# A change to a kernel

A Trainium2 kernel in raw Bass. Each change is traced through the code before it is run; then its result is given, and at the end why.

## The inputs

From the reference program:

~~~python
D_MODEL = 1024
BATCH = 1
SEQ = 128
DEPTH = 1
DEC_BATCH = 1
DEC_SEQ = 512
PAST_LEN = 128
F32 = jnp.float32
GRID_W = 64
D_MIX = 512
A_HEADS = 8
A_HD = 64
A_LORA_W = 64
A_LORA_A = 64
A_LORA_G = 128
B_HEADS = 8
B_HD = 64
WIN_R = 8
WIN_C = 16
C_GROUP = 16
C_GROUPS = D_MIX // C_GROUP
C_STATE = 64
N_EXPERTS = 64
TOP_K = 8
N_GROUPS = 8
TOPK_GROUPS = 4
D_EXPERT = 128
D_SHARED = 128
ROUTED_SCALE = 2.5
LN_EPS = 1e-5
GN_EPS = 64e-5
NEG = -1e30
Q_BLOCK = 128
DN_ALPHA = (2 * DEPTH) ** 0.25
DN_BETA = (8 * DEPTH) ** -0.25
A_COLS = 3 * D_MIX + 2 * A_LORA_W + 2 * A_LORA_A + A_LORA_G
IN_COLS = A_COLS + 3 * D_MIX + D_MIX + 3 * D_MODEL
kernel_name = 'hybrid_rwkv7_natten_s5_moe_diffusion_step'
~~~

The reference program's inputs, by name, type and shape:

~~~text
x_prompt: float32 [1, 128, 1024]
x_sample: float32 [1, 512, 1024]
c: float32 [1, 1024]
cache_na_k: float32 [1, 1, 8, 128, 64]
cache_na_v: float32 [1, 1, 8, 128, 64]
state_rwkv: float32 [1, 1, 2, 8, 64, 64]
state_s5_re: float32 [1, 1, 2, 32, 64]
state_s5_im: float32 [1, 1, 2, 32, 64]
c_ctx: float32 [1024]
w_ada: float32 [1, 1024, 6144]
b_ada: float32 [1, 6144]
w_in: float32 [1, 1024, 7040]
rwkv_mu: float32 [1, 1920]
rwkv_w0: float32 [1, 2, 512]
rwkv_w2: float32 [1, 2, 64, 512]
rwkv_a0: float32 [1, 2, 512]
rwkv_a2: float32 [1, 2, 64, 512]
rwkv_g2: float32 [1, 128, 512]
rwkv_kk: float32 [1, 512]
rwkv_ka: float32 [1, 512]
rwkv_rk: float32 [1, 512]
rwkv_gn_g: float32 [1, 512]
rwkv_gn_b: float32 [1, 512]
na_rpb: float32 [1, 8, 15, 31]
s5_a_re: float32 [1, 2, 32, 64]
s5_a_im: float32 [1, 2, 32, 64]
s5_log_dt: float32 [1, 2, 32]
s5_b_re: float32 [1, 32, 64, 16]
s5_b_im: float32 [1, 32, 64, 16]
s5_c_re: float32 [1, 32, 16, 64]
s5_c_im: float32 [1, 32, 16, 64]
s5_d: float32 [1, 512]
s5_w_glu: float32 [1, 512, 512]
s5_b_glu: float32 [1, 512]
w_branch: float32 [1, 3, 512, 1024]
w_out: float32 [1, 1024, 1024]
ln1_g: float32 [1, 1024]
ln1_b: float32 [1, 1024]
router_w: float32 [1, 1024, 64]
router_bias: float32 [1, 64]
exp_w_gate: float32 [1, 64, 1024, 128]
exp_w_up: float32 [1, 64, 1024, 128]
exp_w_down: float32 [1, 64, 128, 1024]
sh_w_gate: float32 [1, 1024, 128]
sh_w_up: float32 [1, 1024, 128]
sh_w_down: float32 [1, 128, 1024]
ln2_g: float32 [1, 1024]
ln2_b: float32 [1, 1024]
~~~

## The kernel

This version passes the check below. Parts that the changes do not touch are left out, as marked.

~~~python
import itertools
from contextlib import ExitStack
import concourse.bass as bass
from concourse import mybir
from concourse.alu_op_type import AluOpType as ALU
F32 = mybir.dt.float32
F32R = mybir.dt.float32r
I32 = mybir.dt.int32
U32 = mybir.dt.uint32
ACT = mybir.ActivationFunctionType
AX = mybir.AxisListType
ds = bass.ds
P = 128
D = 1024
# ... lines 15 to 19 left out
MT = MIX // P
HEADS, HD = 8, 64
# ... lines 22 to 24 left out
GRID_W, WIN_C, WIN_R = 64, 16, 8
# ... lines 26 to 42 left out
    def __init__(self, eng, sem, base=0):
        self.eng, self.sem, self.base, self.n = eng, sem, base, 0
# ... lines 45 to 92 left out
def s5_cmul(eng, link, out_re, out_im, xr, xi, yr, yi, t, negate_im=False):
# ... lines 94 to 106 left out
def front_phase(nc, m, a):
    with ExitStack() as ctx:
        def sb(name, shape, dt=F32):
            return ctx.enter_context(nc.sbuf_tensor(name, shape, dt))
        def pb(name, shape):
            return ctx.enter_context(nc.psum_tensor(name, shape, F32))
# ... lines 113 to 128 left out
        def s5b(name, shape):
            return s5c.enter_context(nc.sbuf_tensor(name, shape, F32))
# ... lines 131 to 139 left out
        rows = s5b("s5_rows", [P, P])
# ... lines 141 to 211 left out
        with nc.Block() as block:
# ... lines 213 to 377 left out
            def _(pe):
                mm, turn = nc.tensor.matmul, nc.tensor.transpose
# ... lines 380 to 662 left out
            def _(dve):
# ... lines 664 to 696 left out
                def power(lo, n, by):
                    for i in range(n):
                        fr, fi, xr, xi = pw[:, 0, by - 1], pw[:, 1, by - 1], pw[:, 0, i], pw[:, 1, i]
# ... lines 700 to 773 left out
                def masked(d, j4):
                    i = 4 * d + j4
                    mk = msk[:, d].rearrange("p t h -> p (t h)").unsqueeze(1).to_broadcast([P, 4, P])
# ... lines 777 to 781 left out
                    for e in range(2):
                        o = tt[:, 8 * j4 + e:8 * j4 + 8:2, :]
                        x = px[e][:].rearrange("p (j q) -> p j q", j=4)
                        if d == 0:
                            V.tensor_tensor(o, x, mk, ALU.mult).then_inc(m.s_t_sb, 1)
# ... lines 787 to 870 left out
                V.tensor_tensor(cm[:].rearrange("p (j c) -> p j c", c=2), ps_ad[:, 32:96].rearrange("p (j c) -> p j c", c=2),
                                m.pcol[:, b0 + 16:b0 + 48].unsqueeze(2).to_broadcast([P, ADA_LATE, 2]), ALU.add).then_inc(m.s_cm, 1)
# ... lines 873 to 875 left out
def s5_scan(nc, m, a):
    NSL = 2 * NC
    with ExitStack() as ctx:
        def sb(name, shape):
            return ctx.enter_context(nc.sbuf_tensor(name, shape, F32))
# ... lines 881 to 890 left out
        def pb(name, shape):
            return ctx.enter_context(nc.psum_tensor(name, shape, F32))
# ... lines 893 to 907 left out
        with nc.Block() as block:
# ... lines 909 to 967 left out
            def _(act):
                for n in range(8):
                    act.wait_ge(m.s_ut_mm, n + 1)
                    by_group = ut[0:NC, n // 2].rearrange("c (g s h) -> c s g h", g=8, s=CH)[:, 4 * (n % 2):4 * (n % 2) + 4]
                    nc.scalar.activation(by_group, ps_u[0:NC, n % 2].rearrange("c s (g h) -> c s g h", g=8),
                                         ACT.Identity).then_inc(m.s_ut_sb, 1)
                for n in range(8):
                    act.wait_ge(m.s_u_mm, n + 1)
                    nc.scalar.activation(u_sb[:, 4 * n:4 * n + 4, :], ps_u[:, n % 2, :, 0:NC], ACT.Identity).then_inc(m.s_u_sb, 1)
                for n in range(16):
                    c, d, j4 = n // 8, n // 4 % 2, n % 4
                    act.wait_ge(m.s_zz_mm, n + 1)
                    nc.scalar.activation(zz[:, c, 4 * j4:4 * j4 + 4, d * NC:(d + 1) * NC], ps_z[:, n % 4, :, 0:NC],
                                         ACT.Identity).then_inc(m.s_zz_sb, 1)
# ... lines 982 to 1020 left out
        with nc.Block() as block:
# ... lines 1022 to 1109 left out
            def _(act):
                def evict(j4):
                    act.wait_ge(m.s_y5_mm, 2 * j4 + 2)
                    nc.scalar.activation(by_token(j4, 1), y_out(j4, 1), ACT.Identity).then_inc(m.s_wt_sb, 1)
# ... lines 1114 to 1138 left out
def rwkv_phase(nc, m, a):
    with ExitStack() as ctx:
        def sb(name, shape):
            return ctx.enter_context(nc.sbuf_tensor(name, shape, F32))
# ... lines 1143 to 1207 left out
def attention_lane(nc, m, a, ctx):
# ... lines 1209 to 1211 left out
    def sb(name, shape):
        return ctx.enter_context(nc.sbuf_tensor(name, shape, F32))
# ... lines 1214 to 1243 left out
    def sp_lane(sp):
# ... lines 1245 to 1267 left out
        for i in range(NT + 1):
            yield
            if i:
                sp.wait_ge(m.n_yz, i)
                t = slice((i - 1) * P, i * P)
# ... lines 1273 to 1275 left out
    def pool_lane(pool):
# ... lines 1277 to 1280 left out
        for h in heads():
            for o in range(HSLOTS):
                if h + 1 < HEADS and o == 6:
                    pool.wait_ge(m.n_rev, 16 * (h + 2))
                    lo = rev[:, :, WIN_C:GRID_W]
                    nc.gpsimd.affine_select(out=lo, in_=lo, compare_op=ALU.is_ge, fill=NEG, base=WIN_C // 2 + GRID_W - WIN_C - 1,
# ... lines 1287 to 1292 left out
    def pe_lane(pe):
# ... lines 1294 to 1303 left out
        for h in range(HEADS):
            q, hr = h // 2, slice((h % 2) * HD, (h % 2 + 1) * HD)
            b, hc = q % 2, slice((h % 2) * HD, (h % 2 + 1) * HD)
# ... lines 1307 to 1345 left out
        V = nc.vector
# ... lines 1347 to 1388 left out
    def act_lane(act):
        A = nc.scalar.activation
        for o in range(HSLOTS):
            yield
        def out(h, i):
# ... lines 1394 to 1396 left out
            A(y_tok[:, i, h * HD:(h + 1) * HD], ps_y[:, P:P + HD], ACT.Identity, scale=rinv[:]).then_inc(m.n_o, 1)
        for h in range(HEADS):
            for i in range(NT):
# ... lines 1400 to 1404 left out
                sl = slice(0, TS + P) if i < QT else slice(TS, TS + P)
                A(p_sb[:, sl], s_sb[:, sl], ACT.Exp, bias=nmax[:], accum_out=rsum[:]).then_inc(m.n_ex, 1)
                yield
                if i < QT:
# ... lines 1409 to 1411 left out
                    A(pT[:, 0:TS], ps_x[:], ACT.Identity).then_inc(m.n_pA, 1)
# ... lines 1413 to 1415 left out
    return sp_lane, pool_lane, pe_lane, dve_lane, act_lane
def rwkv_units(nc, m, a):
# ... lines 1418 to 1423 stand in the diff
        sig, kd, bd, r_in, kk = (sb(x, [P, MT, P]) for x in ("ru_sig", "ru_kd", "ru_bd", "ru_r", "ru_kk"))
        rh, ah = (sb(x, [P, 2, MT, P]) for x in ("rc_r", "rc_a"))
        kh, bh, rkd = (sb(x, [P, MT, P]) for x in ("rc_k", "rc_b", "rc_rkd"))
        cs, dm, dp = (sb(x, [P, MT, P]) for x in ("rc_cs", "rc_dm", "rc_dp"))
        ex = sb("rc_ex", [P, 3, MT, P])
# ... lines 1429 to 1437 stand in the diff
        ys, yq = sb("rc_ys", [P, HEADS, HD]), sb("rc_yq", [P, HEADS, HD])
        mv = sb("rc_mv", [P, 4, HEADS])
        banks = ctx.enter_context(nc.psum_tensor("ps_c", [P, 4, MT, P], F32))
# ... lines 1441 to 1451 stand in the diff
        g_sp, g_pe, g_act = gate_lane(nc, m, a, ctx)
        t_sp, t_pool, t_pe, t_dve, t_act = attention_lane(nc, m, a, ctx)
        def chunk(n):
            i, d = n // 2, n % 2
# ... lines 1456 to 1464 stand in the diff
            @block.sync
            def _(sp):
                fill = Lane(t_sp(sp), g_sp(sp))
                def load(n):
                    t = slice(chunk(n) * P, (chunk(n) + 1) * P)
                    if n:
                        sp.wait_ge(m.c_d, n)
                        sp.wait_ge(m.c_stage, n)
                    for buf, u in ((sig, U_SIG + n % 2), (r_in, U_R), (kk, U_KK), (kd, U_KD + n % 2), (bd, U_BD + n % 2)):
                        sp.dma_start(buf[:], m.u_dram[u, :, :, t]).then_inc(m.c_sg if buf is sig else m.c_in, 16)
# ... lines 1475 to 1478 left out
                sp.dma_start(m.vt[:], m.vtok_dram.rearrange("t p c -> p t c")).then_inc(m.c_vt, 16)
                sp.dma_start(m.lg[:], m.lg_dram).then_inc(m.c_vt, 16)
# ... lines 1481 to 1491 left out
            def _(pe):
                mm = nc.tensor.matmul
                fill = Lane(t_pe(pe), g_pe(pe))
                fill(FILL_START)
                for n in range(UNITS):
# ... lines 1497 to 1523 stand in the diff
                        last.then_inc(m.c_kb_mm, 1)
                    fill(FILL_TURNED[1])
                    pe.wait_ge(m.c_kb, n * 2 + 1)
# ... lines 1527 to 1555 stand in the diff
                            for q in range(MT):
                                for e in range(2):
                                    last = mm(bank[2 + e][:, q, 0:HD], akt[:, e, q, :], vh(n, 2 * q + e), start=False, stop=(q == MT - 1))
                                    if q == MT - 1:
                                        last.then_inc(m.c_rh_mm, 1)
# ... lines 1561 to 1587 stand in the diff
                        for e in range(2):
                            mm(bank[2 + e][:, q, 0:HD], r_[half[e], q, :], sts[half[e], q, :], start=(q == 0), stop=False)
                    for q in range(MT):
# ... lines 1591 to 1603 stand in the diff
                            h = 2 * q + e
                            mm(s_ps[half[e], q, 0:HD], ktok[:, h * HD:(h + 1) * HD], vh(n, h), start=(q == 0), stop=False)
                    fill(FILL_STATE)
                    pe.wait_ge(m.c_un, n + 1)
                    for e in range(2):
                        for q in range(MT):
                            last = mm(bank[2 + e][:, q, 0:HD], rbt[:, e, q, :], un[:, e, q, :], start=False, stop=(q == MT - 1))
                        last.then_inc(m.c_y_mm, 1)
                    for q in range(MT):
                        for e in range(2):
                            h = 2 * q + e
                            last = mm(s_ps[half[e], q, 0:HD], btok[:, h * HD:(h + 1) * HD], un[:, e, q, :], start=False,
# ... lines 1616 to 1620 left out
            def _(dve):
                V = nc.vector
                fill = Lane(t_dve(dve), iter(()))
                def scans(n):
                    dve.wait_ge(m.c_sg, 16 * (n + 1))
                    if n:
                        dve.wait_ge(m.c_ex, n)
                    for q in range(MT):
                        last = V.tensor_tensor_scan(cs[:, q, :], ones[:], sig[:, q, :], 0.0, ALU.mult, ALU.add)
                    last.then_inc(m.c_cs, 1)
                    dve.wait_ge(m.c_cs, n * 2 + 1)
                    V.tensor_tensor(dm[:], cs[:], cs[:, :, P // 2 - 1:P // 2].to_broadcast([P, MT, P]), ALU.subtract).then_inc(m.c_cs, 1)
                    dve.wait_ge(m.c_cs, n * 2 + 2)
                    V.tensor_tensor(dp[:], dm[:], sig[:], ALU.subtract).then_inc(m.c_d, 1)
                def sums(n):
                    dve.wait_ge(m.c_y, n * 2 + 2)
# ... lines 1637 to 1639 left out
                def squares(n):
                    dve.wait_ge(m.c_sq, n + 1)
                    V.tensor_reduce(mv[:, 2], yq[:], AX.X, ALU.add).then_inc(m.c_sqs, 1)
# ... lines 1643 to 1651 stand in the diff
                fill(FILL_START)
                for n in range(UNITS):
                    d = n % 2
                    if n // 2 == STEPS:
                        V.memset(m.st[:, d], 0.0).then_inc(m.c_stz, 1)
                        dve.wait_ge(m.c_stz, d + 1)
# ... lines 1658 to 1675 stand in the diff
                                    bank[2][:, 0:1, 0:HEADS], ALU.add).then_inc(m.c_bo, 1)
                    if n:
                        squares(n - 1)
# ... lines 1679 to 1699 stand in the diff
                            if n:
                                dve.wait_ge(m.c_s_mm, n)
                            if n >= 2:
                                dve.wait_ge(m.c_st, n - 1)
                            dve.wait_ge(m.c_ex, n + 1)
                            V.tensor_tensor(sts[:], m.st[:, d], fs[:, d, 0].unsqueeze(2).to_broadcast([P, MT, HD]),
                                            ALU.mult).then_inc(m.c_sts, 1)
                        if j < LJ - 1:
# ... lines 1708 to 1710 left out
                    V.tensor_tensor(m.st[:, d], sts[:], s_ps[:, :, 0:HD], ALU.add).then_inc(m.c_s, 1)
                    dve.wait_ge(m.c_s, n + 1)
                    V.tensor_tensor(m.st[:, d], m.st[:, d], fs[:, d, 1].unsqueeze(2).to_broadcast([P, MT, HD]),
# ... lines 1714 to 1719 left out
            def _(act):
                A = nc.scalar.activation
                fill = Lane(t_act(act), g_act(act))
                def exps(n, k):
                    d, c = n % 2, DECAY_C
                    if k == 0:
                        act.wait_ge(m.c_d, n + 1)
                        if n:
                            act.wait_ge(m.c_stage, n)
# ... lines 1729 to 1734 left out
                    A(fs[:, d, d], cs[:, :, P // 2 - 1], ACT.Exp, scale=-c)
                    A(fs[:, d, 1 - d], dm[:, :, P - 1], ACT.Exp, scale=-c).then_inc(m.c_ex, 1)
                def squares(n):
                    act.wait_ge(m.c_yc, n + 1)
                    A(yq[:], ys[:], ACT.Square).then_inc(m.c_sq, 1)
                for k in range(3):
                    exps(0, k)
# ... lines 1742 to 1751 stand in the diff
                    fill(FILL_LAST + FILL_TURNED[0])
                    for b, out in ((2, ktok), (3, btok)):
                        act.wait_ge(m.c_kb_mm, n * 2 + b - 1)
# ... lines 1755 to 1765 stand in the diff
                                A(rhs[:, e], bank[2 + e][:, :, 0:HD], ACT.Identity).then_inc(m.c_rh, 1)
                            fill(FILL_RHS)
# ... lines 1768 to 1771 left out
                        if j < LJ - 1:
# ... lines 1773 to 1775 left out
                    A(un[:], u_ps, ACT.Identity, scale=-1.0).then_inc(m.c_un, 1)
# ... lines 1777 to 1779 left out
                    for e in range(2):
                        act.wait_ge(m.c_y_mm, n * 2 + e + 1)
                        A(ys[:, e:HEADS:2, :], bank[2 + e][:, :, 0:HD], ACT.Identity).then_inc(m.c_y, 1)
# ... lines 1783 to 1786 left out
            def _(pool):
                G = nc.gpsimd
                fill = Lane(t_pool(pool), iter(()))
                def hats(n):
                    d = n % 2
                    pool.wait_ge(m.c_ex, n + 1)
                    pool.wait_ge(m.c_in, 64 * (n + 1))
# ... lines 1794 to 1798 left out
                    G.tensor_tensor(bh[:], bd[:], ex[:, 1], ALU.mult).then_inc(m.c_ab, 1)
                    G.tensor_tensor(kh[:], kd[:], ex[:, 1], ALU.mult)
                    G.tensor_tensor(rh[:, d], r_in[:], ex[:, 0], ALU.mult)
                    G.tensor_tensor(rkd[:], r_in[:], kd[:], ALU.mult).then_inc(m.c_stage, 1)
                def centre(n):
                    pool.wait_ge(m.c_mu, n + 1)
                    G.tensor_tensor(ys[:], ys[:], mv[:, 1].unsqueeze(2).to_broadcast([P, HEADS, HD]), ALU.subtract).then_inc(m.c_yc, 1)
                def scaled(n):
# ... lines 1807 to 1809 left out
                    G.tensor_tensor(ys[:], ys[:], mv[:, 3].unsqueeze(2).to_broadcast([P, HEADS, HD]), ALU.mult).then_inc(m.c_nrm, 1)
# ... lines 1811 to 1817 left out
                for n in range(UNITS):
                    d = n % 2
                    if n:
# ... lines 1821 to 1838 stand in the diff
                            fill(FILL_MID)
                        if j == 4 and n + 1 < UNITS:
                            hats(n + 1)
                        if j < LJ - 1:
# ... lines 1843 to 1847 left out
def rwkv_finish(nc, m, a):
    with ExitStack() as ctx:
        def sb(name, shape):
            return ctx.enter_context(nc.sbuf_tensor(name, shape, F32))
# ... lines 1852 to 1861 left out
        with nc.Block() as block:
# ... lines 1863 to 1888 left out
            def _(pool):
                for t in range(NT):
                    nc.gpsimd.tensor_tensor(bv[:, t], m.vt[:, t].rearrange("p (h v) -> p h v", h=HEADS),
                                            m.bon[:, t].unsqueeze(2).to_broadcast([P, HEADS, HD]), ALU.mult).then_inc(m.f_bv, 1)
# ... lines 1893 to 1906 left out
            def _(act):
                for d in range(2):
                    act.wait_ge(m.f_s_mm, d + 1)
                    nc.scalar.activation(so[:, d].rearrange("v h k -> v (h k)"), ps_s[0:HD, d, :], ACT.Identity).then_inc(m.f_s, 1)
                for t in range(NT):
                    act.wait_ge(m.f_t_mm, t + 1)
                    nc.scalar.activation(ya[:, :, t * P:(t + 1) * P], ps_t[:, t % 2, :].rearrange("p (q c) -> p q c", q=MT),
                                         ACT.Identity).then_inc(m.f_t, 1)
# ... lines 1915 to 1918 left out
def merge_phase(nc, m, a):
# ... lines 1920 to 1924 left out
    with ExitStack() as c2:
        def sb2(name, shape, dt=F32):
            return c2.enter_context(nc.sbuf_tensor(name, shape, dt))
# ... lines 1928 to 1943 left out
        with nc.Block() as block:
            @block.sync
            def _(sp):
                for t, (n, f) in enumerate(ORDER):
# ... lines 1948 to 1963 left out
            def _(pool):
                G = nc.gpsimd
                for t in range(LAST):
# ... lines 1967 to 1969 left out
                    G.tensor_tensor(w_lo[:, t % 2], w[:, t % 4], w_hi[:, t % 2].bitcast(F32), ALU.subtract).then_inc(m.g_wlo, 1)
            @block.tensor
            def _(pe):
                for t in range(LAST):
# ... lines 1974 to 1979 left out
                    for o, sl in ((pb_0[:, b, 0:NH], slice(0, NH)), (pb_1[:, b, 0:NH], slice(NH, N))):
# ... lines 1981 to 1987 left out
            def _(act):
                A = nc.scalar.activation
                def rounded(t):
# ... lines 1991 to 1993 left out
                    A(w_hi[:, t % 2], w[:, t % 4], ACT.Identity).then_inc(m.g_whi, 1)
                def branch(b):
# ... lines 1996 to 1998 left out
                    A(y_hi[:, b % 2], y_in[:, b % 2], ACT.Identity).then_inc(m.g_yhi, 1)
                rounded(0)
                for k in range(MT):
                    act.wait_ge(y_quarter[k], 16)
                    A(y_hi[:, 0, k], y_in[:, 0, k], ACT.Identity).then_inc(m.g_yhi, 1)
# ... lines 2004 to 2015 left out
            def _(dve):
                V = nc.vector
                def branch(b):
                    dve.wait_ge(m.g_yhi, MT + b)
                    V.tensor_tensor(y_lo[:, b % 2], y_in[:, b % 2], y_hi[:, b % 2].bitcast(F32), ALU.subtract).then_inc(m.g_ylo, 1)
                for k in range(MT):
                    dve.wait_ge(m.g_yhi, k + 1)
                    V.tensor_tensor(y_lo[:, 0, k], y_in[:, 0, k], y_hi[:, 0, k].bitcast(F32), ALU.subtract).then_inc(m.g_ylo, 1)
                for t, (n, f) in enumerate(ORDER):
# ... lines 2025 to 2049 left out
def residual_router_phase(nc, m, a):
# ... lines 2051 to 2054 left out
    with ExitStack() as ctx:
        def sb(name, shape, dt=F32):
            return ctx.enter_context(nc.sbuf_tensor(name, shape, dt))
# ... lines 2058 to 2069 left out
        before, ones = sb("ro_before", [P, P]), sb("ro_ones", [P, P])
# ... lines 2071 to 2082 left out
        ps_c = ctx.enter_context(nc.psum_tensor("ps_rc", [P, NT + 1, E_N], F32))
        ps_j, ps_je = ps_t[:, 0, :], ps_t[:, 1, :]
        pg = {(0, 0): ps_o[:, 1, 0:TS], (1, 0): ps_o[:, 1, TS:2 * TS], (0, 1): ps_o[:, 0, 0:TP], (1, 1): ps_o[:, 0, TS:TS + TP]}
        halves = (slice(0, TS), slice(TS, N))
# ... lines 2087 to 2092 left out
        with nc.Block() as block:
# ... lines 2094 to 2108 left out
            def _(pool):
# ... lines 2110 to 2131 left out
                for c, sl in enumerate(halves):
# ... lines 2133 to 2140 left out
            def _(pe):
                mm = nc.tensor.matmul
                def project(t):
                    if t >= 2:
                        pe.wait_ge(m.o_tp, t - 1)
                    for h in range(2):
                        for k in range(FT):
                            last = mm(ps_o[:, t % 2, ts512(h)], mT[:, k, t * P:(t + 1) * P], wo[:, k, ts512(h)],
# ... lines 2149 to 2159 left out
                def logits(t):
# ... lines 2161 to 2165 left out
                    for k in range(KT):
                        last = mm(ps[:, t, :], m.h2T[:, k, t * P:(t + 1) * P], rw[:, k, :], start=(k == 0), stop=(k == KT - 1))
# ... lines 2168 to 2230 left out
            def _(act):
# ... lines 2232 to 2235 left out
                def turned(t):
                    for h in range(2):
                        act.wait_ge(m.o_t_mm, 2 * t + h + 1)
                        A(m.h2T[:, 4 * h:4 * h + 4, t * P:(t + 1) * P], ps_t[:, h].rearrange("p (k c) -> p k c", k=4),
                          ACT.Identity).then_inc(m.o_ht, 1)
# ... lines 2241 to 2252 left out
                for c, sl in enumerate(halves):
                    act.wait_ge(m.u_up, c + 1)
                    A(sg[:, sl], pg[0, c], ACT.Silu).then_inc(m.u_sg, 1)
                    A(hu[:, sl], pg[1, c], ACT.Identity).then_inc(m.u_hu, 1)
                for t in range(NT):
                    for n in (2 * t, 2 * t + 1):
                        act.wait_ge(m.u_dn, n + 1)
                        A(m.acc[:, n // 2, ts512(n % 2)], ps_o[:, (n // 2 + 1) % 2, ts512(n % 2)], ACT.Identity).then_inc(m.u_acc, 1)
            @block.vector
            def _(dve):
# ... lines 2263 to 2267 left out
                def residual(t):
# ... lines 2269 to 2274 left out
                    V.tensor_scalar(x, x, mv[:, t, 0:1], mv[:, t, 3:4], ALU.subtract, ALU.mult).then_inc(m.o_nrm, 1)
# ... lines 2276 to 2372 left out
def moe_phase(nc, m, a):
    with ExitStack() as ctx:
        def sb(name, shape, dt=F32):
            return ctx.enter_context(nc.sbuf_tensor(name, shape, dt))
# ... lines 2377 to 2402 left out
        with nc.Block() as block:
# ... lines 2404 to 2451 left out
            def _(pe):
                mm = nc.tensor.matmul
# ... lines 2454 to 2487 left out
            def _(act):
                def turned(s, n):
                    act.wait_ge(m.j_turn, n + 1)
                    wait(act, m.j_up, n - 1)
                    nc.scalar.activation(xT[:, s], ps_x[:, s].rearrange("p (k c) -> p k c", k=KT), ACT.Identity).then_inc(m.j_xt, 1)
# ... lines 2493 to 2509 left out
            def _(dve):
# ... lines 2511 to 2515 left out
                def rows(i, s):
# ... lines 2517 to 2538 left out
def combine_phase(nc, m, a):
    with ExitStack() as ctx:
        def sb(name, shape, dt=F32):
            return ctx.enter_context(nc.sbuf_tensor(name, shape, dt))
        NR, HALF, BYPE = 8, TOPK // 2, 6
        own = sb("cb_rows", [P, NR - 3, HALF, D])
        diag = sb("cb_diag", [P, 3, BYPE, P])
        rows = [own[:, r] for r in range(NR - 3)] + [m.xg[:]]
# ... lines 2547 to 2560 left out
        with nc.Block() as block:
            @block.sync
            def _(sp):
                y_tok = m.yj_dram.rearrange("(t p j) d -> t p j d", p=P, j=TOPK)
                for q in range(2 * NT):
# ... lines 2566 to 2571 left out
                    if q == 0:
                        sp.dma_start(rows[0][:, 0:HALF // 2], y_tok[0, :, 0:HALF // 2, :]).then_inc(m.e_first, 16)
# ... lines 2574 to 2645 left out
def build(nc, a):
# ... lines 2647 to 2661 left out
    with ExitStack() as ctx:
        m.phase_sems = []
        def sb(stack, name, shape):
            return stack.enter_context(nc.sbuf_tensor(name, shape, F32))
# ... lines 2666 to 2672 left out
            m.lev = sb(mixer, "lev", [P, 2, LEVELS, P])
# ... lines 2674 to 2743 left out
~~~

## The check

Each version is built for the chip and then run in the instruction-level simulator with its race detector on. The run must end, and the outputs must be finite and agree with the reference within bounds. A version can fail by a data race, a semaphore race, a deadlock, NaN or inf, wrong values, a read of memory that it has not written, or a refusal by the build. The simulator fills memory that was never written with NaN and refuses most reads of bytes that still belong to an earlier tile.

## Change 1, to the kernel above

~~~diff
--- before.py
+++ after.py
@@ -1418,6 +1418,7 @@
     STEPS = TS // P
     UNITS = 2 * (STEPS + 1)
     LJ = LEVELS - 1
+    SB = HD // 2
     with ExitStack() as ctx:
         def sb(name, shape):
             return ctx.enter_context(nc.sbuf_tensor(name, shape, F32))
@@ -1429,9 +1430,11 @@
         fs = sb("rc_fs", [P, 2, 2, MT])
         ones = sb("rc_ones", [P, P])
         akt, rkt, rbt = (sb(x, [P, 2, MT, P]) for x in ("rc_akt", "rc_rkt", "rc_rbt"))
-        lo, lc, xi, yi, yx, gg, lj = (sb(x, [P, 2, MT, HD]) for x in
-                                      ("rc_l", "rc_lc", "rc_x", "rc_y", "rc_yx", "rc_g", "rc_lj"))
-        levc, idc = sb("rc_lev", [P, 2, LJ, HD]), sb("rc_id", [P, HD])
+        lo, lc, gg, x64, yc64 = (sb(x, [P, 2, MT, HD]) for x in ("rc_l", "rc_lc", "rc_g", "rc_xh", "rc_yh"))
+        xi, yi = sb("rc_x", [P, 2, MT, SB]), sb("rc_y", [P, 2, MT, SB])
+        g32, lj = gg[:, :, :, 0:SB], gg[:, :, :, SB:HD]
+        yx = sb("rc_yx", [P, 2, 2, MT, HD])
+        levc, idc = sb("rc_lev", [P, 2, LJ - 1, SB]), sb("rc_id", [P, SB])
         ktok, btok = sb("rc_ktok", [P, MIX]), sb("rc_btok", [P, MIX])
         sts = sb("rc_sts", [P, MT, HD])
         rhs, un = sb("rc_rhs", [P, 2, MT, HD]), sb("rc_un", [P, 2, MT, HD])
@@ -1441,11 +1444,11 @@
         bank = [banks[:, i] for i in range(4)]
         u_ps = bank[0].rearrange("p q c -> p (q c)").rearrange("p (e q v) -> p e q v", e=2, q=MT)
         s_ps = bank[1]
-        (m.c_vt, m.c_sg, m.c_ab, m.c_in, m.c_one, m.c_cs, m.c_d, m.c_ex, m.c_stage, m.c_gr, m.c_L, m.c_gd, m.c_y1, m.c_xd, m.c_x1, m.c_lj, m.c_g,
+        (m.c_vt, m.c_sg, m.c_ab, m.c_in, m.c_one, m.c_cs, m.c_d, m.c_ex, m.c_stage, m.c_gr, m.c_L, m.c_gd, m.c_y1, m.c_xd, m.c_x1, m.c_exp, m.c_lj, m.c_g,
          m.c_gsb, m.c_yg, m.c_xg, m.c_yup, m.c_xup, m.c_kb_mm, m.c_kb, m.c_bo_mm, m.c_bo, m.c_stz, m.c_sts, m.c_rh_mm,
          m.c_rh, m.c_u_mm, m.c_un, m.c_y_mm, m.c_y, m.c_s_mm, m.c_s, m.c_st, m.c_sum, m.c_mu, m.c_yc, m.c_sq, m.c_sqs,
          m.c_var, m.c_pow, m.c_nrm, m.c_gn) = sems(
-            nc, m, "c_vt c_sg c_ab c_in c_one c_cs c_d c_ex c_stage c_gr c_L c_gd c_y1 c_xd c_x1 c_lj c_g c_gsb c_yg c_xg c_yup c_xup "
+            nc, m, "c_vt c_sg c_ab c_in c_one c_cs c_d c_ex c_stage c_gr c_L c_gd c_y1 c_xd c_x1 c_exp c_lj c_g c_gsb c_yg c_xg c_yup c_xup "
             "c_kb_mm c_kb c_bo_mm c_bo c_stz c_sts c_rh_mm c_rh c_u_mm c_un c_y_mm c_y c_s_mm c_s c_st c_sum c_mu c_yc "
             "c_sq c_sqs c_var c_pow c_nrm c_gn")
         m.a_q = sb("at_q", [P, 2, N])
@@ -1456,9 +1459,16 @@
             return i if d == 0 or i == STEPS else STEPS - 1 - i
         def bc4(x):
             return x.unsqueeze(1).to_broadcast([P, MT, x.shape[-1]])
+        def wide(x):
+            return x.unsqueeze(1).unsqueeze(1).to_broadcast([P, 2, MT, SB])
         half = [slice(e * HD, (e + 1) * HD) for e in range(2)]
         def coupling(d):
             return (half[1], half[0]) if d == 0 else (half[0], half[1])
+        quarter = [slice(c * SB, (c + 1) * SB) for c in range(4)]
+        def blocks(d):
+            return [(quarter[2 * b + 1 - d], quarter[2 * b + d]) for b in range(2)]
+        def within(block):
+            return slice(block.start % HD, block.start % HD + SB)
         def vh(n, h):
             return m.vt[:, chunk(n), h * HD:(h + 1) * HD]
         with nc.Block() as block:
@@ -1497,27 +1507,45 @@
                     d = n % 2
                     pe.wait_ge(m.c_ab, n + 1)
                     r_, a_, k_, b_ = rh[:, d], ah[:, d], kh[:], bh[:]
-                    for k, (l, r) in enumerate(((a_, b_), (b_, a_), (k_, a_), (k_, r_), (b_, r_))):
-                        if k == 0 and n:
-                            pe.wait_ge(m.c_un, n)
-                            pe.wait_ge(m.c_s, n)
-                        if k == 1 and n:
-                            pe.wait_ge(m.c_y, n * 2)
+                    rows, cols = coupling(d)
+                    if n:
+                        pe.wait_ge(m.c_un, n)
+                        pe.wait_ge(m.c_s, n)
+                    for q in range(MT):
+                        for c, own in enumerate(quarter):
+                            for e in range(2):
+                                both = b_[half[e], q, half[c // 2]].rearrange("p (s i) -> p s i", s=2)
+                                mm(bank[e][own, q, 0:HD].rearrange("p (s i) -> p s i", s=2), a_[half[e], q, own],
+                                   both if c % 2 == 0 else both[:, ::-1], start=True, stop=True)
+                    for q in range(MT):
+                        for e in range(2):
+                            last = mm(bank[e][rows, q, HD:P], a_[half[e], q, rows], b_[half[e], q, cols], start=True, stop=True)
+                            if q == MT - 1:
+                                last.then_inc(m.c_gr, 1)
+                    if n:
+                        pe.wait_ge(m.c_y, n * 2)
+                    for q in range(MT):
+                        for c, own in enumerate(quarter):
+                            for e in range(2):
+                                last = mm(bank[2 + e][own, q, 0:SB], b_[half[e], q, own], a_[half[e], q, own], start=True, stop=True)
+                                if q == MT - 1 and c == 3:
+                                    last.then_inc(m.c_gr, 1)
+                    for k, (l, r) in ((2, (k_, a_)), (3, (k_, r_)), (4, (b_, r_))):
                         if k == 2:
                             fill(FILL_GRAM)
                             pe.wait_ge(m.c_stage, n + 1)
-                            pe.wait_ge(m.c_L, n * 3 + 3)
+                            pe.wait_ge(m.c_L, n * 2 + 2)
                         if k == 4:
                             fill(FILL_LAST)
                         if k >= 3:
-                            pe.wait_ge(m.c_gd, n * 8 + 2 * k - 4)
+                            pe.wait_ge(m.c_gd, n * 7 + 2 * k - 5)
                         for q in range(MT):
                             for e in range(2):
                                 last = mm(bank[2 * (k % 2) + e][:, q, :], l[half[e], q, :], r[half[e], q, :], start=True, stop=True)
                                 if q == MT - 1:
                                     last.then_inc(m.c_gr, 1)
                     fill(FILL_TURNED[0])
-                    pe.wait_ge(m.c_gd, n * 8 + 6)
+                    pe.wait_ge(m.c_gd, n * 7 + 5)
                     for b, x in ((2, kh), (3, bh)):
                         for q in range(MT):
                             last = nc.tensor.transpose(bank[b][:, q, :], x[:, q, :], m.ident[:])
@@ -1527,29 +1555,32 @@
                     for q in range(MT):
                         last = mm(bank[2][:, 0, 2 * q:2 * q + 2], rkd[:, q, :], m.rkh[:, q, :], start=True, stop=True)
                     last.then_inc(m.c_bo_mm, 1)
-                    rows, cols = coupling(d)
                     for j in range(LJ):
-                        for g in range(2):
-                            c = n * (2 * LJ) + 2 * j + g
-                            if j < LJ - 1:
-                                pe.wait_ge(m.c_lj, n * (2 * LJ - 2) + 2 * j + g + 1)
-                            if j == 0:
-                                pe.wait_ge(m.c_y1, n * 2 + g + 1)
-                                pe.wait_ge(m.c_gd, n * 8 + 8)
-                            else:
-                                pe.wait_ge(m.c_yup, c - 1)
-                            for q in range(MT):
+                        if j < LJ - 2:
+                            pe.wait_ge(m.c_lj, n * (LJ - 2) + j + 1)
+                        if j == 0:
+                            pe.wait_ge(m.c_y1, n + 1)
+                            pe.wait_ge(m.c_gd, n * 7 + 7)
+                        else:
+                            pe.wait_ge(m.c_yup, n * LJ + j)
+                        if j == LJ - 1:
+                            pe.wait_ge(m.c_exp, n * 3 + 1)
+                        for q in range(MT):
+                            for e in range(2):
                                 if j == LJ - 1:
-                                    last = mm(bank[g][cols, q, 0:HD], lc[rows, g, q, :], yi[rows, g, q, :], start=True, stop=True)
+                                    last = mm(bank[e][cols, q, 0:HD], lc[rows, e, q, :], yx[rows, d, e, q, :], start=True, stop=True)
+                                elif j == LJ - 2:
+                                    for r32, c32 in blocks(d):
+                                        last = mm(bank[e][c32, q, 0:SB], lo[r32, e, q, SB:HD], yi[r32, e, q, :], start=True, stop=True)
                                 else:
-                                    for b in half:
-                                        last = mm(bank[g][b, q, 0:HD], lj[b, g, q, :], yi[b, g, q, :], start=True, stop=True)
-                            last.then_inc(m.c_g, 1)
+                                    for b in quarter:
+                                        last = mm(bank[e][b, q, 0:SB], lj[b, e, q, :], yi[b, e, q, :], start=True, stop=True)
+                        last.then_inc(m.c_g, 1)
                         if j == LJ - 1:
                             if n == 0:
                                 pe.wait_ge(m.c_vt, 32)
                             pe.wait_ge(m.c_sts, n + 1)
-                            pe.wait_ge(m.c_xup, (n + 1) * (2 * LJ - 2))
+                            pe.wait_ge(m.c_xup, (n + 1) * (LJ - 1))
                             for q in range(MT):
                                 for e in range(2):
                                     mm(bank[2 + e][:, q, 0:HD], a_[half[e], q, :], sts[half[e], q, :], start=(q == 0), stop=False)
@@ -1561,27 +1592,36 @@
                             fill(FILL_RHS)
                         else:
                             fill(FILL_MID)
-                        for g in range(2):
-                            c = n * (2 * LJ) + 2 * j + g
-                            pe.wait_ge(m.c_gsb, c + 1)
-                            if j == 0:
-                                pe.wait_ge(m.c_x1, n * 2 + g + 1)
-                                if g == 0:
-                                    pe.wait_ge(m.c_bo, n + 1)
+                        pe.wait_ge(m.c_gsb, n * LJ + j + 1)
+                        if j == 0:
+                            pe.wait_ge(m.c_x1, n + 1)
+                            pe.wait_ge(m.c_bo, n + 1)
+                            pe.wait_ge(m.c_kb, n * 2 + 2)
+                        else:
+                            pe.wait_ge(m.c_xup, n * (LJ - 1) + j)
+                        if j == LJ - 1:
+                            pe.wait_ge(m.c_exp, n * 3 + 3)
+                        for q in range(MT):
+                            for e in range(2):
+                                if j == LJ - 1:
+                                    last = mm(bank[e][cols, q, 0:HD], x64[cols, e, q, :], gg[cols, e, q, :], start=True, stop=True)
+                                elif j == LJ - 2:
+                                    for r32, c32 in blocks(d):
+                                        last = mm(bank[e][c32, q, 0:SB], xi[c32, e, q, :], g32[c32, e, q, :], start=True, stop=True)
                                 else:
-                                    pe.wait_ge(m.c_kb, n * 2 + 2)
-                            else:
-                                pe.wait_ge(m.c_xup, n * (2 * LJ - 2) + 2 * j - 2 + g + 1)
+                                    for b in quarter:
+                                        last = mm(bank[e][b, q, 0:SB], xi[b, e, q, :], g32[b, e, q, :], start=True, stop=True)
+                        last.then_inc(m.c_yg, 1)
+                        if j < LJ - 1:
                             for q in range(MT):
-                                for b in half if j < LJ - 1 else (cols,):
-                                    last = mm(bank[g][b, q, 0:HD], xi[b, g, q, :], gg[b, g, q, :], start=True, stop=True)
-                            last.then_inc(m.c_yg, 1)
-                            if j < LJ - 1:
-                                for q in range(MT):
-                                    for b in half:
-                                        last = mm(bank[2 + g][b, q, 0:HD], gg[b, g, q, :], xi[b, g, q, :], start=True, stop=True)
-                                last.then_inc(m.c_xg, 1)
-                        if j < LJ - 1:
+                                for e in range(2):
+                                    if j == LJ - 2:
+                                        r32, c32 = blocks(d)[cols.start // HD]
+                                        last = mm(bank[2 + e][r32, q, 0:SB], g32[c32, e, q, :], xi[c32, e, q, :], start=True, stop=True)
+                                    else:
+                                        for b in quarter:
+                                            last = mm(bank[2 + e][b, q, 0:SB], g32[b, e, q, :], xi[b, e, q, :], start=True, stop=True)
+                            last.then_inc(m.c_xg, 1)
                             fill(FILL_LEVEL)
                     pe.wait_ge(m.c_rh, n * 2 + 2)
                     for q in range(MT):
@@ -1591,13 +1631,13 @@
                         for e in range(2):
                             mm(bank[2 + e][:, q, 0:HD], rkt[:, e, q, :], vh(n, 2 * q + e), start=False, stop=False)
                     fill(FILL_SOLVE)
-                    pe.wait_ge(m.c_yup, (n + 1) * (2 * LJ))
+                    pe.wait_ge(m.c_yup, (n + 1) * LJ)
                     for e in range(2):
                         for q in range(MT):
-                            mm(u_ps[cols, e, q, :], yi[cols, e, q, :], rhs[cols, e, q, :], start=True, stop=True)
+                            mm(u_ps[cols, e, q, :], yc64[cols, e, q, :], rhs[cols, e, q, :], start=True, stop=True)
                     for e in range(2):
                         for q in range(MT):
-                            last = mm(u_ps[rows, e, q, :], yx[:, e, q, :], rhs[:, e, q, :], start=True, stop=True)
+                            last = mm(u_ps[rows, e, q, :], yx[:, d, e, q, :], rhs[:, e, q, :], start=True, stop=True)
                     last.then_inc(m.c_u_mm, 1)
                     for q in range(MT):
                         for e in range(2):
@@ -1643,9 +1683,12 @@
                     dve.wait_ge(m.c_sqs, n + 1)
                     V.tensor_scalar(mv[:, 3], mv[:, 2], 1.0 / HD, GN_EPS, ALU.mult, ALU.add).then_inc(m.c_var, 1)
                 V.memset(m.yo[:], 0.0)
-                for b in half:
-                    V.tensor_copy(levc[b], m.lev[b, :, 0:LJ, b])
+                for b in quarter:
+                    V.tensor_copy(levc[b], m.lev[b, :, 0:LJ - 1, b])
                     V.tensor_copy(idc[b], m.ident[b, b])
+                V.memset(yx[:], 0.0)
+                V.memset(yc64[:], 0.0)
+                V.memset(x64[:], 0.0)
                 V.memset(ones[:], 1.0).then_inc(m.c_one, 1)
                 dve.wait_ge(m.c_one, 1)
                 scans(0)
@@ -1658,18 +1701,19 @@
                     if n:
                         sums(n - 1)
                     dve.wait_ge(m.c_gr, n * 10 + 4)
-                    for b in half:
-                        mk = levc[b, 1 - d, 0].unsqueeze(1).unsqueeze(1).to_broadcast([HD, 2, MT, HD])
-                        V.tensor_tensor(yi[b], banks[b, 2:4, :, b], mk, ALU.mult).then_inc(m.c_gd, 1)
+                    if n:
+                        dve.wait_ge(m.c_exp, n * 3)
+                    mk = wide(levc[:, 1 - d, 0])
+                    V.tensor_tensor(yi[:], banks[:, 2:4, :, 0:SB], mk, ALU.mult).then_inc(m.c_gd, 1)
                     fill(FILL_GRAM)
                     for k, out in ((2, akt), (3, rkt), (4, rbt)):
                         mk = m.smask[:, 1 - d] if k == 2 else m.imask[:, 1 - d]
                         dve.wait_ge(m.c_gr, n * 10 + 2 * k + 2)
                         for e in range(2):
                             V.tensor_tensor(out[:, e], bank[2 * (k % 2) + e][:], bc4(mk), ALU.mult).then_inc(m.c_gd, 1)
-                    dve.wait_ge(m.c_gd, n * 8 + 2)
-                    for e in range(2):
-                        V.tensor_tensor(yi[:, e], yi[:, e], bc4(idc[:]), ALU.add).then_inc(m.c_y1, 1)
+                    dve.wait_ge(m.c_gd, n * 7 + 1)
+                    V.tensor_tensor(yi[:], yi[:], wide(idc[:]),
+                                    ALU.add).then_inc(m.c_y1, 1)
                     fill(FILL_LAST + FILL_TURNED)
                     dve.wait_ge(m.c_bo_mm, n + 1)
                     V.tensor_tensor(m.bon[:, chunk(n):chunk(n) + 1, :], m.bon[:, chunk(n):chunk(n) + 1, :],
@@ -1679,21 +1723,25 @@
                     for j in range(LJ):
                         if j < LJ - 1:
                             fill(FILL_MID)
-                        for g in range(2):
-                            c = n * (2 * LJ) + 2 * j + g
-                            rows, cols = coupling(d)
-                            if j == LJ - 1:
-                                dve.wait_ge(m.c_yup, c - 1)
-                                V.tensor_copy(yx[rows, g], yi[rows, g])
-                            dve.wait_ge(m.c_yg, c + 1)
+                        rows, cols = coupling(d)
+                        dve.wait_ge(m.c_yg, n * LJ + j + 1)
+                        if j < LJ - 2:
                             if j == 0:
-                                dve.wait_ge(m.c_y1, n * 2 + g + 1)
-                            if j == LJ - 1:
-                                V.tensor_scalar(yx[cols, g], bank[g][cols, :, 0:HD], -1.0, None, ALU.mult).then_inc(m.c_yup, 1)
-                            else:
-                                V.tensor_tensor(yi[:, g], yi[:, g], bank[g][:, :, 0:HD], ALU.subtract).then_inc(m.c_yup, 1)
-                                dve.wait_ge(m.c_xg, n * (2 * LJ - 2) + 2 * j + g + 1)
-                                V.tensor_tensor(xi[:, g], xi[:, g], bank[2 + g][:, :, 0:HD], ALU.subtract).then_inc(m.c_xup, 1)
+                                dve.wait_ge(m.c_y1, n + 1)
+                            V.tensor_tensor(yi[:], yi[:], banks[:, 0:2, :, 0:SB], ALU.subtract).then_inc(m.c_yup, 1)
+                            dve.wait_ge(m.c_xg, n * (LJ - 1) + j + 1)
+                            V.tensor_tensor(xi[:], xi[:], banks[:, 2:4, :, 0:SB], ALU.subtract).then_inc(m.c_xup, 1)
+                        elif j == LJ - 2:
+                            of_rows, of_cols = blocks(d)[rows.start // HD], blocks(d)[cols.start // HD]
+                            V.tensor_scalar(yx[of_rows[1], d, :, :, within(of_rows[0])], banks[of_rows[1], 0:2, :, 0:SB], -1.0, None,
+                                            ALU.mult)
+                            V.tensor_scalar(yc64[of_cols[1], :, :, within(of_cols[0])], banks[of_cols[1], 0:2, :, 0:SB], -1.0, None,
+                                            ALU.mult).then_inc(m.c_yup, 1)
+                            dve.wait_ge(m.c_xg, n * (LJ - 1) + j + 1)
+                            V.tensor_scalar(x64[of_cols[0], :, :, within(of_cols[1])], banks[of_cols[0], 2:4, :, 0:SB], -1.0, None,
+                                            ALU.mult).then_inc(m.c_xup, 1)
+                        else:
+                            V.tensor_scalar(yx[cols, d], banks[cols, 0:2, :, 0:HD], -1.0, None, ALU.mult).then_inc(m.c_yup, 1)
                         if j == 0 and n + 1 < UNITS:
                             scans(n + 1)
                         if j == 1:
@@ -1742,10 +1790,9 @@
                 fill(FILL_START)
                 for n in range(UNITS):
                     act.wait_ge(m.c_gr, n * 10 + 2)
-                    for b in half:
-                        A(lo[b], banks[b, 0:2, :, b], ACT.Identity).then_inc(m.c_L, 1)
+                    A(lo[:], banks[:, 0:2, :, 0:HD], ACT.Identity).then_inc(m.c_L, 1)
                     rows, cols = coupling(n % 2)
-                    A(lc[rows], banks[rows, 0:2, :, cols], ACT.Identity).then_inc(m.c_L, 1)
+                    A(lc[rows], banks[rows, 0:2, :, HD:P], ACT.Identity).then_inc(m.c_L, 1)
                     fill(FILL_GRAM)
                     if n:
                         squares(n - 1)
@@ -1755,11 +1802,11 @@
                         A(out[:], bank[b][:].rearrange("p q c -> p (q c)"), ACT.Identity).then_inc(m.c_kb, 1)
                     fill(FILL_TURNED[1])
                     for j in range(LJ):
-                        for g in range(2):
-                            c = n * (2 * LJ) + 2 * j + g
-                            act.wait_ge(m.c_g, c + 1)
-                            b = cols if j == LJ - 1 else slice(0, P)
-                            A(gg[b, g], bank[g][b, :, 0:HD], ACT.Identity).then_inc(m.c_gsb, 1)
+                        act.wait_ge(m.c_g, n * LJ + j + 1)
+                        if j == LJ - 1:
+                            A(gg[cols], banks[cols, 0:2, :, 0:HD], ACT.Identity).then_inc(m.c_gsb, 1)
+                        else:
+                            A(g32, banks[:, 0:2, :, 0:SB], ACT.Identity).then_inc(m.c_gsb, 1)
                         if j == LJ - 1:
                             for e in range(2):
                                 act.wait_ge(m.c_rh_mm, n * 2 + 2)
@@ -1821,18 +1868,30 @@
                         centre(n - 1)
                     if n == 0:
                         pool.wait_ge(m.c_one, 1)
-                    pool.wait_ge(m.c_L, n * 3 + 2)
-                    for e in range(2):
-                        G.tensor_tensor(xi[:, e], lo[:, e], bc4(levc[:, d, 0]), ALU.mult).then_inc(m.c_xd, 1)
-                        pool.wait_ge(m.c_xd, n * 2 + e + 1)
-                        G.tensor_tensor(xi[:, e], xi[:, e], bc4(idc[:]), ALU.add).then_inc(m.c_x1, 1)
+                    pool.wait_ge(m.c_L, n * 2 + 1)
+                    G.tensor_tensor(xi[:], lo[:, :, :, 0:SB], wide(levc[:, d, 0]), ALU.mult).then_inc(m.c_xd, 1)
+                    pool.wait_ge(m.c_xd, n + 1)
+                    G.tensor_tensor(xi[:], xi[:], wide(idc[:]), ALU.add).then_inc(m.c_x1, 1)
                     fill(FILL_GRAM + FILL_LAST + FILL_TURNED)
                     for j in range(LJ):
-                        for g in range(2 if j < LJ - 1 else 0):
-                            c = n * (2 * LJ) + 2 * j + g
+                        if j < LJ - 2:
                             if j:
-                                pool.wait_ge(m.c_g, c - 1)
-                            G.tensor_tensor(lj[:, g], lo[:, g], bc4(levc[:, d, j + 1]), ALU.mult).then_inc(m.c_lj, 1)
+                                pool.wait_ge(m.c_g, n * LJ + j)
+                            G.tensor_tensor(lj, lo[:, :, :, 0:SB], wide(levc[:, d, j + 1]), ALU.mult).then_inc(m.c_lj, 1)
+                        if j == LJ - 2:
+                            rows, cols = coupling(d)
+                            pool.wait_ge(m.c_yup, n * LJ + j)
+                            for b in blocks(d)[rows.start // HD]:
+                                last = G.tensor_copy(yx[b, d, :, :, within(b)], yi[b])
+                            last.then_inc(m.c_exp, 1)
+                            for b in blocks(d)[cols.start // HD]:
+                                last = G.tensor_copy(yc64[b, :, :, within(b)], yi[b])
+                            last.then_inc(m.c_exp, 1)
+                            pool.wait_ge(m.c_xup, n * (LJ - 1) + j)
+                            for b in blocks(d)[cols.start // HD]:
+                                last = G.tensor_copy(x64[b, :, :, within(b)], xi[b])
+                            last.then_inc(m.c_exp, 1)
+                            pool.wait_ge(m.c_exp, n * 3 + 3)
                         if j == 1 and n:
                             scaled(n - 1)
                         if j < LJ - 1:
~~~

### Trace

1. Hunks in order.
- `SB = HD // 2` = 32.
- SBUF: `xi`, `yi` shrink to SB; new `x64`, `yc64`; `g32`, `lj` become the two halves of `gg`; `yx` gains a direction axis.
- New semaphore `c_exp`; helpers `wide`, `quarter`, `blocks`, `within`.
- PE grams: quarter-tiled matmuls into banks 0 to 3; `c_L` counts 2 a unit, `c_gd` 7.
- PE levels: `g` merges into an inner `e` loop; three cases, j < LJ-2, LJ-2, LJ-1.
- PE solve reads `yc64`, `yx[:, d]`.
- DVE: memsets of `yx`, `yc64`, `x64`; merged mask, add and update ops.
- ACT: one `lo` copy, one `lc` copy, one `g32` or `gg[cols]` copy a level.
- Pool: merged `xi`, `lj`; copies into `yx`, `yc64`, `x64` on `c_exp`.

2. Constants. `LEVELS` is left out. A doubling over P = 128 suggests LEVELS = 7, LJ = 6, used below: block sizes 2 to 32 at init and j = 0..3, 64 at j = 4, 128 at j = 5. MT = 4.

3. Do the counts meet? `c_gr` a unit: 2 (coupling, e = 0, 1 at q = 3) + 2 (c = 3) + 6 = 10, matching `n * 10 + 2`, `+ 4`, `+ 2 * k + 2`. `c_gd`: 1 + 6 = 7. k = 3 waits for 7n+1 (`yi` has read banks 2, 3); k = 4 for 7n+3 (`akt` done); transposes 7n+5 (`rkt` done); j = 0 7n+7 (`rbt` done). `c_lj` gives 4 a unit and PE waits 4n+j+1 for j = 0..3. `c_yup` 6, `c_xup` and `c_xg` 5, `c_exp` 3. The last wait, `(n + 1) * LJ`, is reached by the j = 5 `tensor_scalar`. No wait exceeds its count.

4. A cycle at j = 4? Pool waits `c_yup` ≥ 6n+4 and `c_xup` ≥ 5n+4, both from DVE j = 3. PE needs `c_exp` only at j = 5. DVE's `c_exp` ≥ 3n is from the previous unit. Every wait points backwards, so no deadlock.

5. Gram matmuls and row tiles. The Trainium skill, page "PSUM — Partial Sum Buffer", states that column tiles may share a bank but writes from different row tiles must not meet in one bank and quadrant. In the grams the row tile is `half[e]` and the bank is `bank[e]` or `bank[2 + e]`; one row group per bank. The coupling matmul reuses `half[e]` on `bank[e]`. Clean by construction.

6. Levels j < 4. Operands at `b`, output `bank[e][b]`: row tile b always writes quadrant b. The X update does the same in banks 2, 3. Different row tiles share a bank, but never a quadrant, as `half` did before.

7. Level j = 4. d = 0: `blocks` = (q1, q0), (q3, q2). First stage: row tile q1 writes quadrant 0, q3 writes quadrant 2. The previous writer of quadrant 0 was row tile q0 at j = 3; `pe.wait_ge(m.c_yup, n * LJ + j)` follows DVE's read of that result. Second stage writes from row tile c32 to c32, after `c_gsb`. The X matmul writes `bank[2 + e][r32]` from row tile c32 after `c_xup` ≥ 5n+4. At j = 5 the rhs group on banks 2, 3 waits `c_xup` ≥ 5n+5, and stage one on banks 0, 1 waits `c_yup` ≥ 6n+5. Each change of row tile on one bank and quadrant here sits behind a semaphore chain.

8. Unwritten PSUM? ACT at j = 4 reads `banks[:, 0:2, :, 0:SB]` on all partitions while only c32 quadrants are fresh; the others hold j = 3 results, finite and written. `lc[rows]` reads `HD:P`, written by the coupling matmul for `rows`. `lo` reads `0:HD`, written for all four quarters.

9. Layout of `lo`. For c even, `both` puts the own block at 0:32; for c odd the reversal does. So 0:SB is the diagonal block and SB:HD the sibling: `lo[r32, :, :, SB:HD]` is L[r32, c32] for either d. Whether the builder accepts the negative outer step `both[:, ::-1]` on a moving operand, the Trainium skill does not say; dim 0 is unchanged, so the partition rule holds.

10. Aliasing of `lj` and `gg`. At j = 5 ACT writes `gg[cols]` over 0:HD, covering `lj`; PE's last `lj` read, j = 3, precedes `c_g` ≥ 6n+6. Next unit, Pool's j = 0 `lj` write follows `c_L` ≥ 2n+1, which follows the gram, which waits `c_un` ≥ n, downstream of `c_yg` for the j = 5 read of `gg`. ACT's `g32` write at j follows `c_g`, which follows `c_yup` ≥ 6n+j; PE's X matmul of j-1 also reads `g32`, but the Trainium skill, page "TensorE: Matmul & The Clock Gate", states matmuls finish in program order, so `c_g` covers it.

11. Values in the 64-wide tiles. `yi` holds Yᵀ blocks, `xi` X blocks. At j = 4, G = L_rcᵀ Y_r, and the second stage gives X_cᵀ G on c32 partitions, columns r32: written to `yx[of_rows[1], ..., within(of_rows[0])]` negated. The X stage gives Gᵀ X_c on r32 partitions, written at `within(of_cols[1])`. The first mirrors the old j = LJ-1 form.

12. Is the fourth corner zero? `yx` has its own d axis, so yes. `yc64` and `x64` have none, but d = 0 uses `cols` = partitions 0:64 and d = 1 uses 64:128, so each half sees one direction only, and the memset zero survives. The memsets precede `c_one`'s increment on DVE, and Pool waits on `c_one` at n = 0.

13. Pool and DVE on `yx`, `yc64`, `x64` at j = 4 write disjoint columns of one partition quarter: diagonal against off-diagonal. PE j = 5 reads `yx[rows, d]` after `c_exp` ≥ 3n+1 and `c_yup` ≥ 6n+5; that increment rides on the second DVE op, queued in order behind the first. `x64` needs `c_exp` ≥ 3n+3 and `c_xup` ≥ 5n+5, both waited, and the former also covers `yc64` for the solve. Pool's copies of `yi` against the next unit's mask write: `dve.wait_ge(m.c_exp, n * 3)`. Pool's next `xi` write follows `pool.wait_ge(m.c_exp, n * 3 + 3)`. Rewrites of `yc64` next unit follow `c_un`.

14. Operands. DVE ops take one PSUM input; Pool touches SBUF only; SBUF inputs share a start quadrant. DVE reads banks 0, 1 while PE writes 2, 3. SBUF: old tiles 7 × 2048 B; new 5 × 2048 + 2 × 1024 + 4096 = 16384 B, with `levc` shrinking from 3072 to 1280 B; growth is small.

15. No certain fault emerges. The riskiest new access is the `gg[cols]` write over `lj`, closed by `act.wait_ge(m.c_g, n * LJ + j + 1)`, with the `yi` overwrite closed by the `c_exp` wait. The open risks are a refusal of `both[:, ::-1]` or of tiles at partition 96, and a race on increments carried by a trailing instruction. The forecast is a pass.

Verdict before the run: it passes the check (chance of passing: 66 in 100).

### Result

The version failed with a data race.

~~~text
RaceCondition: Serialization hazard (Pool instruction with Q7 core 2 reading SBUF partitions 32-47 then Pool instruction with Q7 core 0 reading SBUF partitions 32-47): the earlier instruction is Pool instruction #199 and engine Pool is only synchronized with Pool instructions through #198 when the current instruction issues; two Q7 cores both reading, or both writing, the same 16 SBUF partitions at the same time can corrupt data and hang the Pool engine (seen on trn2 hardware). Make the Pool engine wait for the earlier instruction's completion before it issues the current one.
Earlier instruction:
I-14398 :  PL TensorScalarAffineSelect out=[dt.float32@at_rev_set:[[960, 64], [64, 15], [1, 48]]] in=[R[Pool_val_-246811958_14399], dt.float32@at_rev_set:[[960, 64], [64, 15], [1, 48]]] base=-56 pattern=[[0, 15], [1, 48]] channel_multiplier=1 compare_op=AluOpType.is_ge fill_value=nan  update:S[n_msk]++1
Current instruction:
I-14404 :  PL TensorCopy out=[dt.float32@rc_yh_set+16416:[[512, 32], [64, 8], [1, 32]]] in=[dt.float32@rc_y_set+8192:[[256, 32], [1, 256]]] 
~~~

## Trying a fix

The message names two Pool reads of SBUF partitions 32-47. Earlier I-14398 is an `affine_select` on 64 partitions of `at_rev`, where core 2 serves them. Current I-14404 starts at `rc_y` 8192 = 32 × 256 and writes `rc_yh` 16416 = 32 × 512 + 32: the new `G.tensor_copy(yc64[b, :, :, within(b)], yi[b])` for `quarter[1]`. Counted from its start, core 0 serves them. The select is #199, likely issued by a `fill`; Pool is only synchronized through #198. The change's quarter copies set this off. A repair can give Pool a completion wait after the attention work and before the copies. The counts of `n_msk` rest on left-out lines, so an own Pool marker on `c_xd` is safer. It also covers the `yx` and `x64` copies.

~~~diff
--- before.py
+++ after.py
@@ -1871,5 +1871,5 @@
                     pool.wait_ge(m.c_L, n * 2 + 1)
                     G.tensor_tensor(xi[:], lo[:, :, :, 0:SB], wide(levc[:, d, 0]), ALU.mult).then_inc(m.c_xd, 1)
-                    pool.wait_ge(m.c_xd, n + 1)
+                    pool.wait_ge(m.c_xd, n * 2 + 1)
                     G.tensor_tensor(xi[:], xi[:], wide(idc[:]), ALU.add).then_inc(m.c_x1, 1)
                     fill(FILL_GRAM + FILL_LAST + FILL_TURNED)
@@ -1882,4 +1882,6 @@
                             rows, cols = coupling(d)
                             pool.wait_ge(m.c_yup, n * LJ + j)
+                            G.memset(gg[:, 0, 0, SB:SB + 1], 0.0).then_inc(m.c_xd, 1)
+                            pool.wait_ge(m.c_xd, n * 2 + 2)
                             for b in blocks(d)[rows.start // HD]:
                                 last = G.tensor_copy(yx[b, d, :, :, within(b)], yi[b])
~~~

The marker starts at partition 0, follows the select on every core, and its completion is awaited before any quarter copy. `c_xd` now rises by two a unit, matching both waits. The marker's column belongs to `lj`, whose last reader precedes the `c_yup` wait; ACT rewrites `gg[cols]` only after level LJ-1, which needs `c_exp`. No space is added. The remaining risk is a left-out Pool operand or another fault hidden behind this race, so a pass is likelier than not. Chance of passing: 77 in 100.

The patched version passed the check.

The run confirms that a completion wait ahead of the quarter copies closes the race; the patched version was not run on a chip. The patch cures the fault and keeps the copies on Pool. It gives up the overlap between earlier Pool work and those copies, and adds one write to an `lj` column each unit. That a `fill` issued the select was inferred, since the `Lane` code is left out. The counts of `n_msk` are left out too, and the patch does not use them. `pool.wait_ge(m.c_exp, n * 3 + 3)` already guards what follows.

## Why change 1 failed

The deciding rule is the check's: two Q7 cores may not both read, or both write, the same 16 partitions without a wait or an explicit drain. The Trainium skill, page "GPSIMD Engine Reference", agrees that consecutive Pool instructions are no barrier. Before the change the printed Pool instructions in the loop started at partition 0. On trn2 the overlap has been seen to corrupt data and hang the engine; whether cores meet depends on timing.

The trace in hindsight. No step looked at the Pool work that a `fill` can issue ahead of the new copies. Step 13 checked the new accesses only for shared bytes, and step 14 said of the engine only "Pool touches SBUF only", which is true but not enough.

The printed code showed the new side: `for b in blocks(d)[cols.start // HD]` starts a Pool copy away from partition 0. It also showed that `fill = Lane(t_pool(pool), iter(()))` can place attention work between levels. How many partitions `rev` covers was left out.

The semaphore counts of step 3 and the byte sums of step 14 recount correctly. Step 15 was wrong to call the `gg[cols]` write the riskiest new access: the Pool copies were. Of its open risks, the patched version keeps `both[:, ::-1]`, tiles at partition 96 and increments carried by a trailing instruction, and it passed the check.

To carry over. When a change adds a Pool instruction, list the Pool instructions that no completion wait or explicit drain separates from it, those interleaved by `fill` included. Count the Q7 cores from the start partition of each operand. A completion wait or an explicit drain is needed where different cores both read, or both write, the same 16 partitions, even in other tensors. Operands that start at the same partition give each group of 16 to the same core, so this rule asks for no wait between them. Bytes that one instruction writes and another uses remain a separate check.
